# A change to a kernel

A Trainium2 kernel in Tile. Each change is traced through the code before it is run; then its result is given, and at the end why.

## The inputs

From the reference program:

~~~python
D_MODEL = 1024
BATCH = 1
SEQ = 1024
DEPTH = 1
ATTN_WIDTH = D_MODEL // 2
ATTN_HEAD_DIM = 64
N_ATTN_HEADS = ATTN_WIDTH // ATTN_HEAD_DIM
MLSTM_WIDTH = D_MODEL - ATTN_WIDTH
N_MLSTM_HEADS = 4
MLSTM_HEAD_DIM = MLSTM_WIDTH // N_MLSTM_HEADS
MLSTM_CHUNK = 64
CONV_WIDTH = 4
DILATED_PATTERNS = ((128, 1), (512, 4), (2048, 16))
ATTN_BLOCK = 128
ATTN_SCALE = ATTN_HEAD_DIM ** -0.5
D_FF = ((8 * D_MODEL // 3 + 255) // 256) * 256
N_MOD = 6
RMS_EPS = 1e-6
IN_SPLITS = (ATTN_WIDTH, ATTN_WIDTH, ATTN_WIDTH,
             MLSTM_WIDTH, MLSTM_WIDTH, MLSTM_WIDTH,
             MLSTM_WIDTH,
             N_MLSTM_HEADS, N_MLSTM_HEADS)
IN_COLS = sum(IN_SPLITS)
kernel_name = "hymba_dilated_attn_mlstm_adaln_block"
_drawn_inputs = setup_inputs
def setup_inputs(seed: int = 0) -> dict:
    key = jax.random.key(seed)
    ks = jax.random.split(key, 20)
    f32 = jnp.float32
    D = D_MODEL
    def nrm(k, shape, scale):
        return jax.random.normal(k, shape, f32) * scale
    b_ada = nrm(ks[15], (DEPTH, N_MOD * D), 0.02)
    gate_cols = jnp.zeros((N_MOD, D), f32).at[2].set(1.0).at[5].set(1.0).reshape(-1)
    b_ada = b_ada + gate_cols
    f_bias = jnp.linspace(3.0, 6.0, N_MLSTM_HEADS, dtype=f32)[None, :]
    return {
        "x": nrm(ks[0], (BATCH, SEQ, D), 1.0),
        "c": nrm(ks[1], (BATCH, D), 1.0),
        "g_mix": 1.0 + nrm(ks[2], (DEPTH, D), 0.02),
        "w_in": nrm(ks[3], (DEPTH, D, IN_COLS), D ** -0.5),
        "w_conv": nrm(ks[4], (DEPTH, CONV_WIDTH, 2 * MLSTM_WIDTH), CONV_WIDTH ** -0.5),
        "b_conv": nrm(ks[5], (DEPTH, 2 * MLSTM_WIDTH), 0.02),
        "b_igate": nrm(ks[6], (DEPTH, N_MLSTM_HEADS), 0.1),
        "b_fgate": f_bias + nrm(ks[7], (DEPTH, N_MLSTM_HEADS), 0.1),
        "q_norm_g": 1.0 + nrm(ks[8], (DEPTH, ATTN_HEAD_DIM), 0.02),
        "k_norm_g": 1.0 + nrm(ks[9], (DEPTH, ATTN_HEAD_DIM), 0.02),
        "mlstm_norm_g": 1.0 + nrm(ks[10], (DEPTH, MLSTM_WIDTH), 0.02),
        "w_out": nrm(ks[11], (DEPTH, D, D), D ** -0.5),
        "g_ffn": 1.0 + nrm(ks[12], (DEPTH, D), 0.02),
        "w_gate": nrm(ks[13], (DEPTH, D, D_FF), D ** -0.5),
        "w_up": nrm(ks[14], (DEPTH, D, D_FF), D ** -0.5),
        "w_down": nrm(ks[16], (DEPTH, D_FF, D), D_FF ** -0.5),
        "w_ada": nrm(ks[17], (DEPTH, D, N_MOD * D), 0.1 * D ** -0.5),
        "b_ada": b_ada,
    }
def setup_inputs(seed=0):
    import zlib
    import numpy as np
    out = dict(_drawn_inputs(seed))
    spreads = {}
    factors = {'g_mix': 4.175,
     'b_conv': 55.541,
     'b_igate': 200.0,
     'q_norm_g': 8.0,
     'k_norm_g': 8.0,
     'mlstm_norm_g': 18.813,
     'g_ffn': 4.129}
    for name, (base, spread) in spreads.items():
        noise = np.random.default_rng([zlib.crc32(name.encode()), seed]).standard_normal(out[name].shape)
        drawn = base * np.exp(spread * noise) if base else spread * noise
        out[name] = __import__('jax').numpy.asarray(drawn.astype(out[name].dtype))
    for name, factor in factors.items():
        out[name] = (out[name] * factor).astype(out[name].dtype)
    return out
~~~

## The kernel

This version passes the check below. Parts that the changes do not touch are left out, as marked.

~~~python
import math
from contextlib import ExitStack
import concourse.bass as bass
import concourse.tile as tile
from concourse import mybir
from concourse._compat import with_exitstack
from concourse.masks import make_identity
F32 = mybir.dt.float32
FR = mybir.dt.float32r
BF = mybir.dt.bfloat16
AF = mybir.ActivationFunctionType
OP = mybir.AluOpType
AX = mybir.AxisListType
P = 128
T = 1024
NT = T // P
D = 1024
ND = D // P
HALF = 512
DFF = 2816
NF = DFF // P
EPS = 1e-6
BIG = 1e30
SLAB = 1040
NSLAB = 39
NORM_ACT, POOL_SPLITS = 1, "c"
NS, NTH, AHEAD, DEPTH = 4, 3, 1, 1
LEAD, LATE, EARLY, PAUSE = 4, 2, 1, 6
NDVE, NPOOL, XLATE = (6,) * 8, (2,) * 8, 0
FETCH = "x0123 a0 x4567 w0 a1 w1 a234567"
LA, LB, LC = 3, 2, 6
L1, L1M, L2, L3 = 2.5, 1, 3, 1
LQ, LQ1, LQ2 = 0, 2, 4
WM, WA, WL, WQ, R2 = 180, 160, 42, 20, 0.8
GA = (0, 0, 2, 7, 10, 16, 20, 24)
PRE = 0
QSCALE = 64 ** -0.5
KSCALE = 128 ** -0.5
IN_GROUPS = ([("vm0", (5 * HALF,), 256), ("vm1", (5 * HALF + 256,), 264)]
             + [(f"c{j}", (3 * HALF + j * P,), P) for j in range(8)]
             + [(f"og{h}", (6 * HALF + h * P,), P) for h in range(4)]
             + [(f"qk{p}", (p * P, HALF + p * P), 256) for p in range(4)]
             + [(f"va{p}", (2 * HALF + p * 256,), 256) for p in range(2)])
PATTERNS = ((128, 1), (512, 4), (2048, 16))
@with_exitstack
def hymba_block(ctx, tc, x, vecs, gate_bias, w_in, w_out, w_gu, w_down, w_ada_m, w_ada, b_ada,
                mask_tab, causal_tab, onehot_tab, out, dbg=None):
    nc = tc.nc
    x, out, w_out, w_down = x[0], out[0], w_out[0], w_down[0]
    consts = ctx.enter_context(tc.tile_pool(name="consts", bufs=1))
    slabs = ctx.enter_context(tc.tile_pool(name="slabs", bufs=NSLAB))
    raws = ctx.enter_context(tc.tile_pool(name="raws", bufs=2))
    psum = ctx.enter_context(tc.tile_pool(name="psum", bufs=1, space=bass.MemoryType.PSUM))
    banks = {"g": 2, "s": 3, "t": 2, "v": 1}
    count = [0]
    lab = ['init']
    def slab(shape, dt=F32, p=P):
        count[0] += 1
        t = slabs.tile([p] + list(shape), dt, tag="slab", name=f"{lab[0]}_slab{count[0]}")
        return t
    def bank(tag, shape=(512,), p=P):
        count[0] += 1
        return psum.tile([p] + list(shape), F32, tag=tag, bufs=banks[tag], name=f"{lab[0]}_ps{tag}{count[0]}")
    def work(pool, tag, shape, dt=F32, bufs=1, p=P):
        count[0] += 1
        return pool.tile([p] + list(shape), dt, tag=tag, bufs=bufs, name=f"{lab[0]}_{tag}{count[0]}")
    def dump(name, ap):
        if dbg is not None and name in dbg:
            nc.sync.dma_start(dbg[name], ap)
    clock = [0.0]
    rate = {}
    def drive(*parts):
        live = [[n, g, c, 0.0] for n, g, c in parts]
        idle = 0
        while live:
            for it in sorted(live, key=lambda it: it[3] / it[2]):
                lab[0] = it[0]
                try:
                    got = next(it[1])
                except StopIteration:
                    live.remove(it)
                    break
                if got is not None:
                    it[3] += got * rate.get(it[0], 1)
                    clock[0] += got
                    idle = 0
                    break
            else:
                idle += 1
                clock[0] += 0.2
                assert idle < 200, "nothing can go on"
    def until(t):
        while clock[0] < t:
            yield None
    bg = []
    def tick(n=1):
        for _ in range(n):
            while bg:
                was = lab[0]
                lab[0] = "ada"
                try:
                    next(bg[0])
                    break
                except StopIteration:
                    bg.pop(0)
                finally:
                    lab[0] = was
    PS = {c: nc.gpsimd if c in POOL_SPLITS else nc.vector for c in "wcomv"}
    mm = nc.tensor.matmul
    def mm3(o, a, b, start, stop):
        mm(o, a[0], b[0], start=start, stop=False)
        mm(o, a[0], b[1], start=False, stop=False)
        mm(o, a[1], b[0], start=False, stop=stop)
    ident = consts.tile([P, P], F32, name="ident")
    make_identity(nc, ident)
    identb = consts.tile([P, P], BF, name="identb")
    make_identity(nc, identb)
    ones = consts.tile([P, P], F32, name="ones")
    nc.gpsimd.memset(ones, 1.0)
    mhalf = consts.tile([P, 1], F32, name="mhalf")
    nc.gpsimd.memset(mhalf, -0.5)
    def h_load(k):
        ada[k] = [slab([4, 2, P]) for _ in range(2)]
        for i in range(2):
            nc.sync.dma_start(ada[k][i], w_ada_m[k, :, i])
    def load_x(t):
        x_t[t] = slab([D])
        nc.sync.dma_start(x_t[t], x[t * P:(t + 1) * P, :])
    def load_vm0():
        i = len(wvm_raw)
        wvm_raw.append(raws.tile([P, 4, 256], F32, tag="raw", name=f"rawvm{i}"))
        nc.sync.dma_start(wvm_raw[i], w_in[:, i * 1024:i * 1024 + 1024].rearrange("p (k n) -> p k n", n=256))
# ... lines 133 to 137 left out
    fetch = {"x": lambda t: load_x(t), "a": lambda k: h_load(k), "w": lambda i: load_vm0()}
    for what in FETCH.split():
        for i in what[1:]:
            fetch[what[0]](int(i))
    gb_row = consts.tile([1, 8], F32, name="gb_row")
# ... lines 143 to 145 left out
    cols = consts.tile([P, P], F32, name="cols")
# ... lines 147 to 149 left out
    qg_c = consts.tile([P, 1], F32, name="qg_c")
    nc.vector.tensor_scalar(qg_c, cols[:, 116:117], -QSCALE, None, op0=OP.mult)
    kg_c = cols[:, 117:118]
    mgh_c = consts.tile([P, 4], F32, name="mgh_c")
    nc.vector.tensor_scalar(mgh_c, mg_c, 0.5, None, op0=OP.mult)
    sc1_m = consts.tile([P, ND], F32, name="sc1_m")
    nc.vector.tensor_scalar(sc1_m, b_ada_c[:, 8:16], 1.0, None, op0=OP.add)
    sc1_f = consts.tile([P, ND], F32, name="sc1_f")
    nc.vector.tensor_scalar(sc1_f, b_ada_c[:, 32:40], 1.0, None, op0=OP.add)
    th_c = consts.tile([P, ND], F32, name="th_c")
    nc.scalar.activation(th_c, c_c, AF.Tanh, scale=0.5)
    hc = consts.tile([P, ND], F32, name="hc")
    nc.vector.tensor_scalar(hc, c_c, 0.5, None, op0=OP.mult)
    cs = consts.tile([P, ND], F32, name="cs")
    nc.vector.scalar_tensor_tensor(cs, th_c, 1.0, hc, op0=OP.add, op1=OP.mult)
    def rstd(ssq, n, bufname):
        r = consts.tile([P, 1], F32, name=bufname)
        nc.gpsimd.tensor_scalar(r, ssq, 1.0 / n, EPS, op0=OP.mult, op1=OP.add)
        nc.gpsimd.tensor_tensor(r, r, mhalf, op=OP.pow)
        return r
    def row_norm(src, dst, tag):
        junk = work(spool, "junk", [D], bufs=2)
        ssq = consts.tile([P, 1], F32, name=f"ssq_{tag}")
        nc.scalar.activation(junk, src, AF.Square, accum_out=ssq)
        r = rstd(ssq, D, f"r_{tag}")
        nc.vector.tensor_scalar(dst, src, r, None, op0=OP.mult)
    spool_cm = tc.tile_pool(name='spool', bufs=1)
    spool = spool_cm.__enter__()
    def x_norm(hf):
        for t in range(4 * hf, 4 * hf + 4):
            row_norm(x_t[t], x_t[t], f"x{t}")
    def split(dst_h, dst_l, src, eng=None):
        nc.scalar.copy(dst_h, src)
        (eng or nc.vector).tensor_tensor(dst_l, src, dst_h.bitcast(F32), op=OP.subtract)
    def load_w(src, n, nk=ND, eng=None):
        per = min(nk, 1024 // n)
        raw = []
        def fetch(k0):
            kk = min(per, nk - k0)
            raw.append(raws.tile([P, kk, n], F32, tag="raw", name=f"{lab[0]}_raw{count[0]}_{k0}"))
            nc.sync.dma_start(raw[-1], src[:, k0 * n:(k0 + kk) * n].rearrange("p (k n) -> p k n", n=n))
        def finish():
            got = []
            for k0 in range(0, nk, per):
                if k0 // per >= len(raw):
                    fetch(k0)
                kk = min(per, nk - k0)
                h, l = slab([kk, n], FR), slab([kk, n], FR)
                split(h, l, raw[k0 // per], eng)
                got += [(h[:, j, :], l[:, j, :]) for j in range(kk)]
            return got
# ... lines 201 to 204 left out
    at = 0
# ... lines 206 to 208 left out
    def load_in(name, eng=None):
        at, n = w_in_at[name]
        return load_w(w_in[:, at:at + ND * n], n, eng=eng)
    hT = []
    mod = consts.tile([P, 2, ND], F32, name="mod")
    wvm = []
    lab[0] = 'start'
    def split_vm0():
        raw = wvm_raw[len(wvm) // 4]
        h, l = slab([4, 256], FR), slab([4, 256], FR)
        split(h, l, raw)
        wvm.extend((h[:, j, :], l[:, j, :]) for j in range(4))
    acc4 = [bank(tag, [2, 256]) for tag in ("g", "g", "s", "s")]
    def h_ada(k):
        acc = []
        for kt in range(NDVE[k] + NPOOL[k]):
            src = ada[k][kt // 4][:, kt % 4]
            c = cs[:, kt:kt + 1]
            if kt == 0:
                acc.append(work(spool, "a0", [2, P], bufs=4))
                nc.vector.tensor_scalar(acc[0], src, c, None, op0=OP.mult)
            elif kt < NDVE[k]:
                nc.vector.scalar_tensor_tensor(acc[0], src, c, acc[0], op0=OP.mult, op1=OP.add)
            else:
                nc.gpsimd.tensor_tensor(src, src, c[:, :, None].to_broadcast([P, 2, P]), op=OP.mult)
                if kt > NDVE[k]:
                    nc.gpsimd.tensor_tensor(src, src, acc[1], op=OP.add)
                    acc[1] = src
                else:
                    acc.append(src)
        part[k] = acc
    def h_mod(k):
        pm = bank("v", [2])
        for s in range(2):
            terms = [(ada[k][kt // 4][:, kt % 4, s, :], cs[:, kt:kt + 1]) for kt in range(NDVE[k] + NPOOL[k], ND)]
            terms += [(a[:, s, :], ones[:, 0:1]) for a in part[k]]
            for i, (u, c) in enumerate(terms):
                mm(pm[:, s:s + 1], u, c, start=i == 0, stop=i == len(terms) - 1)
        nc.vector.scalar_tensor_tensor(mod[:, 0, k:k + 1], pm[:, 0:1], sc1_m[:, k:k + 1], gmix_c[:, k:k + 1],
                                       op0=OP.add, op1=OP.mult)
        nc.vector.tensor_tensor(mod[:, 1, k:k + 1], pm[:, 1:2], b_ada_c[:, k:k + 1], op=OP.add)
    def h_t(k, hf):
        if len(hT) == k:
            hT.append([None, None])
        pt = bank("t", [4, P])
        for j in range(4):
            nc.tensor.transpose(pt[:, j, :], x_t[hf * 4 + j][:, k * P:(k + 1) * P], ident)
        hT[k][hf] = modulated(pt, mod, k, work(spool, "hw", [HALF], bufs=3))
    def modulated(pt, m, k, hw):
        nc.scalar.activation(hw, pt.rearrange("p a b -> p (a b)"), AF.Identity,
                             bias=m[:, 1, k:k + 1], scale=m[:, 0, k:k + 1])
        d = slab([2, HALF], FR)
        split(d[:, 0, :], d[:, 1, :], hw)
        return d
    def h_mm(k, hf):
        wh, wl = wvm[k]
        for t in range(4 * hf, 4 * hf + 4):
            st = [hT[k][t // 4][:, i, (t % 4) * P:(t % 4 + 1) * P] for i in range(2)]
            o = acc4[t // 2][:, t % 2, :]
            first, last = k == 0 and t % 2 == 0, k == ND - 1 and t % 2 == 1
            mm(o, st[0], wh, start=first, stop=False)
            mm(o, st[0], wl, start=False, stop=False)
            mm(o, st[1], wh, start=False, stop=last)
    part = {}
    first = []
    x_norm(0)
    h_ada(0)
    h_mod(0)
    if not XLATE:
        x_norm(1)
    split_vm0()
    h_ada(1)
    h_t(0, 0)
    if not XLATE:
        h_t(0, 1)
    for k in range(ND):
        if k + 2 < ND:
            h_ada(k + 2)
        if k + 1 < ND:
            h_mod(k + 1)
            h_t(k + 1, 0)
            if k >= XLATE:
                h_t(k + 1, 1)
        h_mm(k, 0)
        if k >= XLATE:
            h_mm(k, 1)
        if k + 1 == XLATE:
            x_norm(1)
            for i in range(k + 2):
                h_t(i, 1)
            for i in range(k + 1):
                h_mm(i, 1)
        if k == 1:
            split_vm0()
    vt = [[slab([4, 2, 130]) for _ in range(2)] for _ in range(2)]
    for hp in range(2):
        for hf in range(2):
            nc.gpsimd.memset(vt[hp][hf][:, :, :, 128:129], 1.0)
            nc.gpsimd.memset(vt[hp][hf][:, :, :, 129:130], 0.0)
    for b in range(4):
        nc.scalar.copy(vt[0][b // 2][:, 2 * (b % 2):2 * (b % 2) + 2, :, 0:128],
                       acc4[b].rearrange("p a (h d) -> p a h d", h=2))
    spool_cm.__exit__(None, None, None)
    def feat(w, hf):
        o = bank("g")
        for k in range(ND):
            mm3(o, w[k], [hT[k][hf][:, i, :] for i in range(2)], k == 0, k == ND - 1)
        return o
    def tok(o, w, t):
        for k in range(ND):
            mm3(o, [hT[k][t // 4][:, i, (t % 4) * P:(t % 4 + 1) * P] for i in range(2)], w[k], k == 0, k == ND - 1)
    def chain(items, early=False):
        n_all = len(items)
        fetched = {0: items[0][0]()}
        w = fetched[0]()
        if early and n_all > 1:
            fetched[1] = items[1][0]()
        for i, (_, n, body) in enumerate(items):
            after_this = i + 1 < n_all
            ready = None
            def prepare():
                if i + 1 not in fetched:
                    fetched[i + 1] = items[i + 1][0]()
                r = fetched[i + 1]()
                if early and i + 2 < n_all:
                    fetched[i + 2] = items[i + 2][0]()
                return r
            if early and after_this:
                ready = prepare()
            for j, cost in enumerate(body(w)):
                if after_this and i + 1 not in fetched and j >= n // LEAD:
                    fetched[i + 1] = items[i + 1][0]()
                if after_this and ready is None and j >= n - LATE:
                    ready = prepare()
                tick()
                yield cost
            if after_this:
                w = ready or prepare()
    gates = consts.tile([P, NT, 8], F32, name="gates")
    pg = bank("v", [8])
    mm(pg, ones[0:1, :], gb_row, start=True, stop=True)
    gbias = consts.tile([P, 8], F32, name="gbias")
    nc.vector.tensor_copy(gbias, pg)
    def vm1(w):
        for t in range(NT):
            o = bank("g", [264])
            tok(o, w, t)
            nc.scalar.copy(vt[1][t // 4][:, t % 4, :, 0:128], o[:, 0:256].rearrange("p (h d) -> p h d", h=2))
            nc.vector.tensor_tensor(gates[:, t, :], o[:, 256:264], gbias, op=OP.add)
            yield 2.7
    fl = lambda t: t.rearrange("p a b -> p (a b)")
    ml = {}
    def gate_seq(pool):
        small = lambda n, shape: consts.tile([P] + shape, F32, name=n)
# ... lines 363 to 379 left out
        for src, dst in ((gates, Aa), (lf, Bc)):
            for hf in range(2):
                pt = bank("t", [4, P], p=4)
                for j in range(4):
                    nc.tensor.transpose(pt[:, j, :], src[:, hf * 4 + j, 0:4], ident)
                nc.scalar.copy(dst[:, hf * 4:hf * 4 + 4, :], pt)
        yield 0.5
        M = slab([NT, P], p=4)
        zero = consts.tile([4, P], F32, name="zero")
# ... lines 389 to 391 left out
        RT = slab([NT, P])
# ... lines 393 to 395 left out
        Mp = consts.tile([4, NT + 1], F32, name="Mp")
# ... lines 397 to 405 left out
        nc.gpsimd.tensor_tensor(RT[96:100], Bc, M, op=OP.add)
        nM = slab([NT, P], FR, p=64)
        nc.gpsimd.memset(nM.bitcast(F32), 0.0)
        nc.vector.tensor_scalar(nM[0:4], M, -1.0, None, op0=OP.mult)
        nc.vector.scalar_tensor_tensor(nM[32:36], M, -1.0, nM[0:4].bitcast(F32), op0=OP.mult, op1=OP.subtract)
        dec = consts.tile([4, NT], F32, name="dec")
# ... lines 412 to 415 left out
        ohr = pool.tile([64, 4, P], FR, name="ohr")
        nc.vector.tensor_copy(ohr, oh)
        ca_f = consts.tile([P, P], F32, name="ca_f")
        nc.sync.dma_start(ca_f, causal_tab)
        ca_b = consts.tile([P, P], BF, name="ca_b")
        nc.vector.tensor_copy(ca_b, ca_f)
        pd = bank("v", [4, NT])
        for h in range(4):
            mm(pd[:, h, :], oh[0:4, h, :], dec, start=True, stop=True)
        decb = small("decb", [4, NT])
        nc.vector.tensor_copy(decb, pd)
        yield 0.3
        aT, wT, inT, eT = (small(n, [NT, 4]) for n in ("aT", "wT", "inT", "eT"))
        for hf in range(2):
            pt = bank("t", [4, P])
            for j in range(4):
                nc.tensor.transpose(pt[:, j, :], RT[:, hf * 4 + j, :], ident)
            sl = slice(hf * 4, hf * 4 + 4)
            nc.vector.tensor_copy(aT[:, sl, :], pt[:, :, 0:4])
            nc.scalar.activation(wT[:, sl, :], pt[:, :, 32:36], AF.Exp)
# ... lines 436 to 443 left out
    def ada_acc(sec, acc):
        for kt in range(ND):
            wa = slab([D])
            nc.sync.dma_start(wa, w_ada[0, kt * P:(kt + 1) * P, sec * D:(sec + 1) * D])
            if kt == 0:
                nc.vector.tensor_scalar(acc, wa, cs[:, 0:1], None, op0=OP.mult)
            else:
                nc.vector.scalar_tensor_tensor(acc, wa, cs[:, kt:kt + 1], acc, op0=OP.mult, op1=OP.add)
            yield
    gt = {}
    def pause(n):
        for _ in range(n):
            yield
    def ada_row(sec):
# ... lines 458 to 465 left out
        for hf in range(2):
            sl = slice(hf * HALF, hf * HALF + HALF)
            o = bank("v")
            mm(o, ones, acc[:, sl], start=True, stop=True)
            nc.scalar.copy(dst[:, sl], o)
    modf = consts.tile([P, 2, ND], F32, name="modf")
    def ada_cols():
        for i, sec in ((0, 4), (1, 3)):
# ... lines 474 to 478 left out
            for k in range(ND):
                mm(o[:, k:k + 1], acc[:, k * P:(k + 1) * P], ones[:, 0:1], start=True, stop=True)
            if i == 0:
                nc.vector.tensor_tensor(modf[:, 0, :], o, sc1_f, op=OP.add)
                nc.vector.tensor_tensor(modf[:, 0, :], modf[:, 0, :], gffn_c, op=OP.mult)
            else:
                nc.vector.tensor_tensor(modf[:, 1, :], o, b_ada_c[:, 24:32], op=OP.add)
    mix = [None] * ND
    def conv_body(pool, h, part):
        chunk = 4 * part + h
        def body(w):
# ... lines 490 to 495 left out
            for hf in range(2):
                o = feat(w, hf)
                o0 = hf * HALF
                nc.scalar.copy(cr[:, 3 + o0:3 + o0 + HALF], o)
                y = dst[hf][:, part, :]
                nc.scalar.activation(y, cr[:, o0 + 3:o0 + 3 + HALF], AF.Identity, bias=bconv_c[:, chunk:chunk + 1],
                                     scale=tap(3))
                for j in range(3):
                    nc.vector.scalar_tensor_tensor(y, cr[:, o0 + j:o0 + j + HALF], tap(j), y,
                                                   op0=OP.mult, op1=OP.add)
                th = work(pool, "cth", [HALF], bufs=2)
                nc.scalar.activation(th, y, AF.Tanh, scale=0.5)
                nc.vector.scalar_tensor_tensor(y, th, 1.0, y, op0=OP.add, op1=OP.mult)
                yield 5.2
        return lambda: load_in(f"c{chunk}", PS["c"]), 2, body
    def og_body(h):
        def body(w):
            sgm[h] = sg = slab([T])
            for hf in range(2):
                o = feat(w, hf)
                sl = slice(hf * HALF, hf * HALF + HALF)
                nc.scalar.activation(sg[:, sl], o, AF.Tanh, scale=0.5)
                nc.vector.tensor_scalar(sg[:, sl], sg[:, sl], 1.0, mgh_c[:, h:h + 1], op0=OP.add, op1=OP.mult)
                yield 5.2
        return lambda: load_in(f"og{h}", PS["c"]), 2, body
    qkm, sgm = {}, {}
    def m_items(pool, h):
        return [conv_body(pool, h, 0), conv_body(pool, h, 1), og_body(h)]
    def mlstm(pool, h):
        while h not in sgm or "eT" not in ml:
            yield None
        qk, sg = qkm[h], sgm[h]
        nM, ohr, ca_b, aT, wT, inT, eT, decb = (ml[n] for n in ("nM", "ohr", "ca_b", "aT", "wT", "inT", "eT", "decb"))
        state = None
        for hf in range(2):
            q = [qk[hf][:, 0, j * P:(j + 1) * P] for j in range(4)]
# ... lines 532 to 534 left out
            pdm = bank("s")
            sl = slice(hf * HALF, hf * HALF + HALF)
            mm(pdm, ohr[:, h, :], fl(nM)[:, sl], start=True, stop=False)
            mm(pdm, identb, ca_b[:, None, :].to_broadcast([P, 4, P]), start=False, stop=True)
            dt = work(pool, "dt", [4, P], bufs=2)
            for j in range(4):
                nc.scalar.activation(dt[:, j, :], pdm[:, j * P:(j + 1) * P], AF.Exp, bias=aT[:, c0 + j, h:h + 1])
            ps = bank("s", [4, P])
            for j in range(4):
                mm(ps[:, j, :], k[j], q[j], start=True, stop=True)
            sd = work(pool, "sd", [4, P], bufs=2)
            nc.vector.tensor_tensor(sd, ps, dt, op=OP.mult)
            pk = bank("t", [4, P])
            for j in range(4):
                nc.tensor.transpose(pk[:, j, :], k[j], ident)
            kt = work(pool, "kt", [4, P], bufs=2)
            nc.scalar.copy(kt, pk)
            wv = work(pool, "wv", [4, 130], bufs=2)
            nc.gpsimd.tensor_tensor(wv, v, wT[:, c0:c0 + 4, h:h + 1].to_broadcast([P, 4, 130]), op=OP.mult)
            yield 1.8
            yield from until(clock[0] + LA)
            num = work(pool, "num", [4, 130], bufs=2)
            for j2 in range(2):
                pu = bank("s", [2, 130])
                js = (2 * j2, 2 * j2 + 1)
                for i, j in enumerate(js):
                    if c0 + j < NT - 1:
                        mm(pu[:, i, :], kt[:, j, :], wv[:, j, :], start=True, stop=True)
                p1 = bank("s", [2, 130])
                for i, j in enumerate(js):
                    mm(p1[:, i, :], sd[:, j, :], v[:, j, :], start=True, stop=True)
                p2 = bank("v", [2, 130])
                an = work(pool, "an", [2, 130], bufs=2)
                yield 0.9
                yield from until(clock[0] + LB)
                for i, j in enumerate(js):
                    cc = c0 + j
                    if cc > 0:
                        mm(p2[:, i, :], q[j], state, start=True, stop=True)
                        nc.scalar.activation(an[:, i, :], p2[:, i, :], AF.Copy, scale=inT[:, cc, h:h + 1])
                    else:
                        nc.gpsimd.memset(an[:, i, :], 0.0)
                    if cc < NT - 1:
                        new = work(pool, "st", [130], bufs=3)
                        if cc == 0:
                            nc.vector.tensor_copy(new, pu[:, i, :])
                        else:
                            nc.vector.scalar_tensor_tensor(new, state, decb[:, h, cc:cc + 1], pu[:, i, :],
                                                           op0=OP.mult, op1=OP.add)
                        state = new
                nc.vector.tensor_tensor(num[:, 2 * j2:2 * j2 + 2, :], p1, an, op=OP.add)
                yield 0.4
            den, ssq, r2 = (work(pool, n, [4, 1], bufs=2) for n in ("den", "ssq", "r2"))
            nq = num[:, :, 128:129]
            nc.vector.scalar_tensor_tensor(den, nq, -1.0, nq, op0=OP.mult, op1=OP.max)
            nc.vector.tensor_tensor(den, den, eT[:, c0:c0 + 4, h:h + 1], op=OP.max)
            nc.vector.reciprocal(den, den)
            hn = work(pool, "hn", [4, P], bufs=2)
            for j in range(4):
                nc.scalar.activation(hn[:, j, :], num[:, j, 0:128], AF.Square, accum_out=ssq[:, j, :])
# ... lines 595 to 603 left out
    def mlstm_out():
        for _ in range(8):
            while not turned:
                yield None
            h, hf, hn, at = turned.pop(0)
            yield from until(at)
            sl = slice(hf * HALF, hf * HALF + HALF)
            if hf == 0:
                mix[4 + h] = slab([T])
            po = bank("t", [4, P])
            for j in range(4):
                nc.tensor.transpose(po[:, j, :], hn[:, j, :], ident)
            nc.vector.tensor_tensor(mix[4 + h][:, sl], fl(po), sgm[h][:, sl], op=OP.mult)
            yield 0.5
    raw_qk, raw_v, qkn, vhl = {}, {}, {}, {}
    def tok_body(name, raws_, key, hfs=(0, 1)):
        def body(w):
            for hf in hfs:
                raw = slab([4, 256])
                for b in range(2):
                    o = bank("g", [2, 256])
                    for i in range(2):
                        tok(o[:, i, :], w, hf * 4 + b * 2 + i)
                    nc.scalar.copy(raw[:, 2 * b:2 * b + 2, :], o)
                    if b:
                        raws_[key, hf] = raw
                    yield 5.2
        return lambda: load_in(name, PS["w"]), 2 * len(hfs), body
    def qk_norm(pool, p, hf):
        while (p, hf) not in raw_qk:
            yield None
        raw = raw_qk[p, hf]
        sq = slab([4, 256])
        nc.scalar.activation(sq, raw, AF.Square)
        yield 0.02
        yield from until(clock[0] + LQ1)
        ss = work(pool, "ss", [16], bufs=2)
        nc.vector.tensor_reduce(ss, sq.rearrange("p a (h d) -> p (a h) d", d=64), axis=AX.X, op=OP.add)
        nc.gpsimd.tensor_scalar(ss, ss, 1.0 / 64, EPS, op0=OP.mult, op1=OP.add)
        nc.gpsimd.tensor_tensor(ss, ss, mhalf.to_broadcast([P, 16]), op=OP.pow)
        yield 0.02
        yield from until(clock[0] + LQ2)
        rv = raw.rearrange("p a (h d) -> p (a h) d", d=64)
        nc.vector.tensor_tensor(rv, rv, ss[:, :, None].to_broadcast([P, 16, 64]), op=OP.mult)
        yield 0.05
        yield from until(clock[0] + LQ)
        out_ = []
        for i, g in enumerate((qg_c, kg_c)):
            dst = slab([2, HALF], FR)
            out_.append(dst)
            pt = bank("t", [4, P])
            for j in range(4):
                nc.tensor.transpose(pt[:, j, :], raw[:, j, i * P:(i + 1) * P], ident)
            pf = fl(pt)
            nc.scalar.activation(dst[:, 0, :], pf, AF.Copy, scale=g)
            nc.vector.scalar_tensor_tensor(dst[:, 1, :], pf, g, dst[:, 0, :].bitcast(F32),
                                           op0=OP.mult, op1=OP.subtract)
            yield 0.5
        qkn[p, hf] = tuple(out_)
    def v_split(pp, hf):
        while (pp, hf) not in raw_v:
            yield None
        vh, vl = slab([4, 256], FR), slab([4, 256], FR)
        split(vh, vl, raw_v[pp, hf], PS['v'])
        vhl[pp, hf] = (vh, vl)
        yield 0.05
    def attention(pool, units):
        flight, state, open_ = [], {}, {}
        def scores(p, m, e):
            q = qkn[p, m // 2][0]
            k = [qkn[p, i][1] for i in range(m // 2 + 1)]
            r = slice(e * 64, e * 64 + 64)
            probs = []
            both = work(pool, "s", [2, HALF], bufs=NS) if m < 2 else None
            for qt in (2 * m, 2 * m + 1):
                n = (qt + 1) * P
                s = both[:, qt % 2, :] if m < 2 else work(pool, "s", [T], bufs=NS)
                mins = work(pool, "mins", [2], bufs=6)
                qs = [q[r, i, (qt % 4) * P:(qt % 4 + 1) * P] for i in range(2)]
                for ch in range((n + 511) // 512):
                    w = min(512, n - ch * 512)
                    o = bank("s")
                    mm3(o[:, 0:w], qs, [k[ch][r, i, 0:w] for i in range(2)], True, True)
                    b0 = 896 - P * qt + ch * 512
                    nc.vector.tensor_tensor_reduce(s[:, ch * 512:ch * 512 + w], o[:, 0:w], btab[:, b0:b0 + w],
                                                   1.0, 3e38, OP.add, OP.min, mins[:, ch:ch + 1])
                if n > 512:
                    nc.vector.tensor_tensor(mins[:, 0:1], mins[:, 0:1], mins[:, 1:2], op=OP.min)
                z = work(pool, "z", [1], bufs=6)
                nc.scalar.activation(s[:, 0:n], s[:, 0:n], AF.Exp, bias=mins[:, 0:1], scale=-1.0, accum_out=z)
                nc.vector.reciprocal(z, z)
                if qt % 2 == NORM_ACT:
                    nc.scalar.activation(s[:, 0:n], s[:, 0:n], AF.Copy, scale=z)
                else:
                    nc.vector.tensor_scalar(s[:, 0:n], s[:, 0:n], z, None, op0=OP.mult)
                probs.append(s)
            return probs
        def turn(m, probs, j0):
            lastp = j0 == 2 * m
            blocks = [(j, i) for j in range(2) for i in range(2) if not (lastp and j and not i)]
            pt = bank("t", [4, P])
            for b, (j, i) in enumerate(blocks):
                nc.tensor.transpose(pt[:, b, :], probs[i][:, (j0 + j) * P:(j0 + j + 1) * P], ident)
            th = work(pool, "th", [HALF], FR, bufs=NTH)
            tl = work(pool, "tl", [HALF], FR, bufs=NTH)
            n = len(blocks) * P
            split(th[:, 0:n], tl[:, 0:n], fl(pt)[:, 0:n])
            return th, tl
        def value(p, m, e, j0, t, pv):
            v = [vhl[p // 2, i] for i in range(m // 2 + 1)]
            vc = slice((p % 2) * P, (p % 2) * P + P)
            for j in range(2):
                kb = j0 + j
                st = [v[kb // 4][i][:, kb % 4, vc] for i in range(2)]
                short = j0 == 2 * m and j
                mm3(pv[:, e, P if short else 0:256], st, [h[:, j * 256:j * 256 + (P if short else 256)] for h in t],
                    kb == 0, kb == 2 * m + 1)
        held, nxt = [0], [0]
        size = lambda u: 1 if units[u][1] < 2 else 2
        def ahead(u):
            while nxt[0] < len(units) and nxt[0] <= u + AHEAD and held[0] + size(nxt[0]) <= NS:
                p, m, e = units[nxt[0]]
                if (p, m // 2) not in qkn:
                    return
                state[nxt[0]] = scores(p, m, e)
                open_[nxt[0]] = clock[0]
                held[0] += size(nxt[0])
                nxt[0] += 1
                yield 0.62 * (m + 0.75)
        pending = []
        pv = [None]
        def finish_one():
            u, j0, t, at = pending.pop(0)
            p, m, e = units[u]
            yield from until(at + L2)
            if j0 == 0 and e == 0:
                yield from until(open_.get("pv", 0) + L3)
                pv[0] = bank("v", [2, 256])
            value(p, m, e, j0, t, pv[0])
            if j0 == 2 * m:
                units_done[0] += 1
                if e == 1:
                    if mix[p] is None:
                        mix[p] = slab([T])
                    for ee in range(2):
                        r = slice(ee * 64, ee * 64 + 64)
                        nc.scalar.copy(mix[p][r, m * 256:(m + 1) * 256], pv[0][r, ee, :])
                    open_["pv"] = clock[0]
                    if m % 2:
                        done.add((p, m // 2))
            yield 0.5 if j0 == 2 * m else 0.64
        for u, (p, m, e) in enumerate(units):
            for j0 in range(0, 2 * m + 1, 2):
                yield from ahead(u)
                while u not in state or (p // 2, m // 2) not in vhl:
                    if pending:
                        yield from finish_one()
                    else:
                        yield None
                    yield from ahead(u)
                yield from until(open_[u] + L1 + L1M * m)
                t = turn(m, state[u], j0)
                if j0 == 2 * m:
                    held[0] -= size(u)
                    del state[u]
                pending.append((u, j0, t, clock[0]))
                yield 0.43
                while len(pending) > DEPTH:
                    yield from finish_one()
        while pending:
            yield from finish_one()
    done = set()
    def when(n):
        while units_done[0] < n:
            yield None
    units_done = [0]
    xm = [None] * NT
    def w_out_load(ks):
        def load():
            raw = []
            for kk in ks:
                raw.append(raws.tile([P, D], F32, tag="raw", name=f"rawo{kk}"))
                nc.sync.dma_start(raw[-1], w_out[kk * P:(kk + 1) * P, :])
                nc.gpsimd.tensor_tensor(raw[-1], raw[-1], gt[2], op=OP.mult)
            def finish():
                ws = {}
                for kk, r in zip(ks, raw):
                    h, l = slab([D], FR), slab([D], FR)
                    split(h, l, r, PS['o'])
                    ws[kk] = (h, l)
                return ws
            return finish
        return load
    def mix_split(kk, hf):
        d = slab([2, HALF], FR)
        split(d[:, 0, :], d[:, 1, :], mix[kk][:, hf * HALF:(hf + 1) * HALF], PS['m'])
        return d
    def w_out_tiles(ks, ws, hf, first):
        mx = {kk: mix_split(kk, hf) for kk in ks}
        for t in range(4 * hf, 4 * hf + 4):
            if first:
                xm[t] = slab([D])
                nc.sync.dma_start(xm[t], x[t * P:(t + 1) * P, :])
            ts = slice((t % 4) * P, (t % 4) * P + P)
            for ch in range(2):
                sl = slice(ch * HALF, ch * HALF + HALF)
                o = bank("g")
                for kk in ks:
                    mm3(o, [mx[kk][:, i, ts] for i in range(2)], [ws[kk][i][:, sl] for i in range(2)],
                        kk == ks[0], kk == ks[-1])
                nc.vector.tensor_tensor(xm[t][:, sl], o, xm[t][:, sl], op=OP.add)
            yield t
    def need(n):
        while not all(v in done for v in n):
            yield None
    kept = {}
    def w_out_body(ks, hfs, first, wait):
        def body(ws):
            rate["mm"] = R2
            kept.update(ws)
            yield from need(wait)
            for hf in hfs:
                for _ in w_out_tiles(ks, ws, hf, first):
                    yield 1.3 * len(ks)
            if len(hfs) == 2:
                for k in ks:
                    del kept[k]
        return w_out_load(ks), 4 * len(hfs), body
    h2T = [[None] * 2 for _ in range(ND)]
    def normed(t):
        n = slab([D])
        ssq = consts.tile([P, 1], F32, name=f"ssq_m{t}")
        nc.scalar.activation(n, xm[t], AF.Square, accum_out=ssq)
        r = rstd(ssq, D, f"r_m{t}")
        nc.vector.tensor_scalar(n, xm[t], r, None, op0=OP.mult)
        return n
    def h2_half(hf, xn):
        for k in range(ND):
            pt = bank("t", [4, P])
            for j in range(4):
                nc.tensor.transpose(pt[:, j, :], xn[j][:, k * P:(k + 1) * P], ident)
            h2T[k][hf] = modulated(pt, modf, k, slab([HALF]))
            yield 0.45
    def last_out(ks, ws, hf, wait, filler=()):
        yield from need(wait)
        xn = []
        for t in w_out_tiles(ks, ws, hf, False):
            xn.append(normed(t))
            yield 1.3 * len(ks)
        for g in filler:
            yield from g
        yield from h2_half(hf, xn)
    prods, wgu = {}, {}
    def gate_up(f, hf):
        res = []
        for i, tag in enumerate("gs"):
            o = bank(tag)
            for k in range(ND):
                mm3(o, wgu[f][i][k], [h2T[k][hf][:, j, :] for j in range(2)], k == 0, k == ND - 1)
            res.append(o)
            yield 5.2
        sp = slab([2, HALF])
        nc.scalar.activation(sp[:, 0, :], res[0], AF.Silu)
        nc.vector.tensor_tensor(sp[:, 1, :], res[1], sp[:, 0, :], op=OP.mult)
        prods[f, hf] = d = slab([2, HALF], FR)
        split(d[:, 0, :], d[:, 1, :], sp[:, 1, :])
    def load_gu(f):
        wgu[f] = [load_w(w_gu[f, :, i], P)() for i in range(2)]
    def load_down(pool, fs):
        wd = []
        for f in fs:
            raw = raws.tile([P, D], F32, tag="raw", name=f"rawd{f}")
            nc.sync.dma_start(raw, w_down[f * P:(f + 1) * P, :])
            nc.gpsimd.tensor_tensor(raw, raw, gt[5], op=OP.mult)
            h, l = work(pool, "wd", [D], FR, bufs=4), work(pool, "wd", [D], FR, bufs=4)
            split(h, l, raw)
            wd.append((h, l))
        return wd
    def down(fs, wd, final):
        for t in range(NT):
            for hf in range(2):
                sl = slice(hf * HALF, hf * HALF + HALF)
                o = bank("ttv"[(2 * t + hf) % 3])
                for i, f in enumerate(fs):
                    pt = prods[f, t // 4]
                    ts = slice((t % 4) * P, (t % 4 + 1) * P)
                    mm3(o, (pt[:, 0, ts], pt[:, 1, ts]), (wd[i][0][:, sl], wd[i][1][:, sl]),
                        i == 0, i == len(fs) - 1)
                nc.vector.tensor_tensor(xm[t][:, sl], o, xm[t][:, sl], op=OP.add)
                if final:
                    nc.sync.dma_start(out[t * P:(t + 1) * P, sl], xm[t][:, sl])
    def run(label, gen):
        lab[0] = label
        for _ in gen:
            pass
    def after(*gens):
        for g in gens:
            yield from g
    def rest(ws):
        for _ in w_out_tiles([6, 7], ws, 1, False):
            yield 2.6
    def tail():
        ws = w_out_load([2, 3])()()
        kept.update(ws)
        w67 = {k: kept.pop(k) for k in (6, 7)}
        yield from last_out([2, 3], ws, 0, ((2, 0), (3, 0)), (rest(w67),))
        for f in range(PRE):
            load_gu(f)
            yield from gate_up(f, 0)
        load_gu(PRE)
        all4 = [0, 1, 2, 3]
        yield from last_out(all4, {k: kept.pop(k) for k in all4}, 1, tuple((p, 1) for p in range(4)),
                            (gate_up(PRE, 0),))
    with tc.tile_pool(name="mwork", bufs=1) as pool:
        drive(("vm2", chain([(lambda: load_in("vm1"), 8, vm1)]), 21))
        bg.append(ada_cols())
        items = [it for h in range(4) for it in m_items(pool, h)]
        items += [tok_body("qk0", raw_qk, 0), tok_body("va0", raw_v, 0)]
        drive(("min", chain(items, EARLY), 165),
              ("ml", after(gate_seq(pool), *[mlstm(pool, h) for h in range(4)]), WL), ("mo", mlstm_out(), 4))
    tick(99)
    dump("hm", mix[5])
    with tc.tile_pool(name="awork", bufs=1) as pool:
        btab = pool.tile([P, T], F32, name="btab")
# ... lines 928 to 931 left out
        early = [tok_body(n, d, i, (hf,)) for hf in range(2)
                 for n, d, i in (("qk1", raw_qk, 1), ("qk2", raw_qk, 2), ("va1", raw_v, 1), ("qk3", raw_qk, 3))]
        items = early + [w_out_body([4, 5], (0, 1), True, ()), w_out_body([6, 7], (0,), False, ()),
                         w_out_body([0, 1], (0,), False, ((0, 0), (1, 0)))]
# ... lines 936 to 939 left out
        att = [attention(pool, [(p, 2 * hf + m, e) for hf in range(2) for p in range(4) for m in range(2) for e in range(2)])]
        drive(("mm", after(chain(items), tail()), WM), ("at", after(*att), WA), ("qn", after(*pre), WQ))
        tick(99)
    with tc.tile_pool(name="fwork", bufs=1) as pool:
        for f in range(NF):
            if (f, 0) not in prods:
                run("gu", gate_up(f, 0))
            if f + 1 < NF and f + 1 not in wgu:
                lab[0] = "gu"
                load_gu(f + 1)
# ... lines 950 to 953 left out
            elif f:
                run("dn", down((f - 2, f - 1), wd, False) or ())
        run("dn", down((NF - 2, NF - 1), wd, True) or ())
_OUTS = [((1, T, D), 'float32')]
def _tables():
    import numpy as np
    d = np.arange(P)[:, None] + 896 - np.arange(T)[None, :]
    mult = sum(((d >= 0) & (d <= win) & (d % dil == 0)).astype(np.int64) for win, dil in PATTERNS)
    tab = np.where(mult > 0, -np.log(np.maximum(mult, 1)), BIG).astype(np.float32)
    s = np.arange(P)
    causal = np.where(s[:, None] > s[None, :], -BIG, 0.0).astype(np.float32)
    onehot = np.zeros((64, 4, P), np.float32)
    for h in range(4):
        onehot[[h, 32 + h], h] = 1.0
    return {"mask_tab": tab, "causal_tab": causal, "onehot_tab": onehot}
def _layout(a):
# ... lines 970 to 972 left out
    at = 0
# ... lines 974 to 978 left out
    def tiles(w, n):
        k, m = w.shape
        return np.ascontiguousarray(w.reshape(k // P, P, m // n, n).transpose(2, 1, 0, 3)).reshape(m // n, P, -1)
    w_in = a["w_in"][0]
    groups = []
    for name, starts, n in IN_GROUPS:
        m = n if len(starts) == 1 else n // len(starts)
        if name == "vm1":
            w = np.concatenate([w_in[:, starts[0]:starts[0] + 256], w_in[:, 7 * HALF:]], axis=1)
# ... lines 988 to 998 left out
def kernel(**inputs):
# ... lines 1000 to 1007 left out
    for name, a in named.items():
        arrays[f"in_{name}_dram"] = a
        args.append(nc.dram_tensor(f"in_{name}_dram", a.shape, _mybir.dt.from_np(a.dtype), kind="ExternalInput").ap())
    for i, (shape, dtype) in enumerate(_OUTS):
        dt = _mybir.dt.from_np(_np.dtype(dtype))
        args.append(nc.dram_tensor(f"out_{i}_dram", shape, dt, kind="ExternalOutput").ap())
# ... lines 1014 to 1019 left out
~~~

## The check

Each version is built for the chip and then run in the instruction-level simulator with its race detector on. The run must end, and the outputs must be finite and agree with the reference within bounds. A version can fail by a data race, a semaphore race, a deadlock, NaN or inf, wrong values, a read of memory that it has not written, or a refusal by the build. The simulator fills memory that was never written with NaN and refuses most reads of bytes that still belong to an earlier tile. Tile gives a tile its slot at its first write; tiles of one tag take their slots in the order in which the code first writes them, while other ready work may be reordered; a deadlock over slots is found when the kernel is built.

## Change 1, to the kernel above

~~~diff
--- before.py
+++ after.py
@@ -26,8 +26,8 @@
 NORM_ACT, POOL_SPLITS = 1, "c"
 NS, NTH, AHEAD, DEPTH = 4, 3, 1, 1
 LEAD, LATE, EARLY, PAUSE = 4, 2, 1, 6
-NDVE, NPOOL, XLATE = (6,) * 8, (2,) * 8, 0
-FETCH = "x0123 a0 x4567 w0 a1 w1 a234567"
+NDVE, NPOOL, XLATE = (6,) * 8, (2,) * 8, 1
+FETCH = "x01 a0 x23 w0 a1 x4567 w1 a234567"
 LA, LB, LC = 3, 2, 6
 L1, L1M, L2, L3 = 2.5, 1, 3, 1
 LQ, LQ1, LQ2 = 0, 2, 4
@@ -270,7 +270,6 @@
             mm(o, st[0], wl, start=False, stop=False)
             mm(o, st[1], wh, start=False, stop=last)
     part = {}
-    first = []
     x_norm(0)
     h_ada(0)
     h_mod(0)
@@ -663,9 +662,11 @@
     def v_split(pp, hf):
         while (pp, hf) not in raw_v:
             yield None
-        vh, vl = slab([4, 256], FR), slab([4, 256], FR)
-        split(vh, vl, raw_v[pp, hf], PS['v'])
-        vhl[pp, hf] = (vh, vl)
+        raw = raw_v[pp, hf].rearrange("p a (h d) -> p a h d", d=64)
+        for i in range(2):
+            v = slab([4, 2, P], FR)
+            split(v[:, :, :, 0:64], v[:, :, :, 64:128], raw[:, :, 2 * i:2 * i + 2, :], PS['v'])
+            vhl[2 * pp + i, hf] = v
         yield 0.05
     def attention(pool, units):
         flight, state, open_ = [], {}, {}
@@ -710,14 +711,14 @@
             split(th[:, 0:n], tl[:, 0:n], fl(pt)[:, 0:n])
             return th, tl
         def value(p, m, e, j0, t, pv):
-            v = [vhl[p // 2, i] for i in range(m // 2 + 1)]
-            vc = slice((p % 2) * P, (p % 2) * P + P)
+            v = [vhl[p, i] for i in range(m // 2 + 1)]
             for j in range(2):
                 kb = j0 + j
-                st = [v[kb // 4][i][:, kb % 4, vc] for i in range(2)]
                 short = j0 == 2 * m and j
-                mm3(pv[:, e, P if short else 0:256], st, [h[:, j * 256:j * 256 + (P if short else 256)] for h in t],
-                    kb == 0, kb == 2 * m + 1)
+                for i, h in enumerate(t):
+                    mm(pv[:, e, P if short else 0:256], v[kb // 4][:, kb % 4, e, :],
+                       h[:, j * 256:j * 256 + (P if short else 256)],
+                       start=kb == 0 and i == 0, stop=kb == 2 * m + 1 and i == 1)
         held, nxt = [0], [0]
         size = lambda u: 1 if units[u][1] < 2 else 2
         def ahead(u):
@@ -745,17 +746,19 @@
                 if e == 1:
                     if mix[p] is None:
                         mix[p] = slab([T])
+                    low = work(pool, "low", [2, 256], bufs=1, p=64)
+                    nc.scalar.copy(low, pv[0][64:128])
                     for ee in range(2):
-                        r = slice(ee * 64, ee * 64 + 64)
-                        nc.scalar.copy(mix[p][r, m * 256:(m + 1) * 256], pv[0][r, ee, :])
+                        nc.vector.tensor_tensor(mix[p][ee * 64:ee * 64 + 64, m * 256:(m + 1) * 256],
+                                                pv[0][0:64, ee, :], low[:, ee, :], op=OP.add)
                     open_["pv"] = clock[0]
                     if m % 2:
                         done.add((p, m // 2))
-            yield 0.5 if j0 == 2 * m else 0.64
+            yield 0.33 if j0 == 2 * m else 0.43
         for u, (p, m, e) in enumerate(units):
             for j0 in range(0, 2 * m + 1, 2):
                 yield from ahead(u)
-                while u not in state or (p // 2, m // 2) not in vhl:
+                while u not in state or (p, m // 2) not in vhl:
                     if pending:
                         yield from finish_one()
                     else:
~~~

### Trace

1. Hunks in order.
- Constants: `XLATE` 0 to 1, `FETCH` reordered (slab tag, raw tag, sync DMA order).
- `first = []` deleted.
- `v_split`: two slabs `[4, 2, P]` FR per (pp, hf), keyed `(2 * pp + i, hf)`.
- `value`: 128-column stationary `v[kb // 4][:, kb % 4, e, :]`, two matmuls instead of three, same bank `pv` (tag v).
- `finish_one`: new tag `low`, `[64, 2, 256]` F32, bufs 1; a ScalarE copy and two VectorE adds into `mix[p]`; smaller yields.
- Loop guard: key `(p, m // 2)`.

2. `FETCH`. Does every tile still load once? x01, x23 and x4567 give x0..x7; a0, a1 and a234567 give eight; w0, w1 give two raws for two slots. `FETCH` uses 8 + 16 = 24 of the 39 slabs. `load_vm0` ignores its digit and numbers by `len(wvm_raw)`, so w0 then w1 stay 0, 1. Nothing is lost.

3. `XLATE = 1`, by hand. Before the loop: `x_norm(0)`, `h_ada(0)`, `h_mod(0)`, `split_vm0()`, `h_ada(1)`, `h_t(0, 0)`; both guarded calls are skipped.
- k=0: `h_ada(2)`, `h_mod(1)`, `h_t(1, 0)`, `h_mm(0, 0)`; then `k + 1 == XLATE`: `x_norm(1)`, `h_t(0, 1)`, `h_t(1, 1)`, `h_mm(0, 1)`.
- k=1: `h_t(2, 0)`, `h_t(2, 1)`, `h_mm(1, 0)`, `h_mm(1, 1)`, then the second `split_vm0`.
- k=4: `h_t(5, ·)`, `h_mm(4, ·)` using `wvm[4]`, present since k=1.
- k=7: no more `h_t`; `h_mm(7, 0)`, `h_mm(7, 1)`.
Every `hT[k][hf]` is filled before its matmul, and none twice. x4..x7 are normalised before `h_t(0, 1)`, the first read.

4. Do the late halves break accumulation in `acc4`? Tokens 0..3 use banks 0 and 1, tokens 4..7 banks 2 and 3. In each bank the k=0, t even matmul has start, and t odd comes after it without start. The Trainium skill's PSUM page says a first_mm matmul clears the bits of the whole bank in the quadrants it writes, and a matmul on clear bits overwrites; it also states that TensorE matmuls start and complete in program order. Thus t odd overwrites, then adds. Halves never share a bank, so the postponed start cannot clear a live group.

5. Slab order at the start. `rows` and the 24 `FETCH` loads, then 2 (`split_vm0`), `h_t(0,0)` 28, `h_t(1,0)` 29, `h_t(0,1)` 30, `h_t(1,1)` 31, `h_t(2,·)` 32–33, `split_vm0` 34–35, `h_t(3,·)` 37, `h_t(4,·)` 39, `h_t(5,·)` 41, up to 45. Can number 40 get a slot? The two slabs of `ada[0]` are last read in `h_mod(0)`, those of `ada[1]` in `h_mod(1)`, both far earlier. `h_mod` reads `part[k]`, whose second entry lies in the ada slab, and that too is finished. Six more are required and ten or more are free by then.

6. The small pool `spool`: tag `a0` has 4 slots and at most three partial sums live (k, k+1, k+2); `hw` rotates through 3 with each reader in the following `split`. The order of `h_ada` and `h_mod` is unchanged. `first` occurs in printed code only as a local in `h_mm` and as a parameter, so its removal unbinds nothing visible.

7. `v_split`. `raw` is `[128, 4, 4, 64]`; for i=0 heads 0, 1, for i=1 heads 2, 3. Each `v` holds 4 × 2 × 128 = 1024 of 1040 floats: columns 0:64 high, 64:128 low. ScalarE writes the high part, VectorE subtracts into the low part; shapes are `[128, 4, 2, 64]` on all operands, three free dimensions, which fits the three 3-D patterns that the VectorE operand page names for tensor_tensor. Both inputs start at partition 0. The bitcast is 4 bytes to 4. Every element a matmul reads is written.

8. Do keys match? Old columns for pair p, head e: `(p % 2) * 128 + e * 64`; new: head index 2i + e with i = p % 2, the same 64 columns. The key `2 * pp + i` equals p. `value` reads `vhl[p, 0..m // 2]`, the guard tests `(p, m // 2)`, and the earlier half was required by earlier units of the same p. Closed by the `while u not in state or (p, m // 2) not in vhl` line.

9. `value`. m=0, j0=0: kb=0 not short, th with start then tl, columns 0:256; kb=1 short, columns 128:256, moving columns 256:384, stop on tl. m=3, last j0=6: kb=6 full, kb=7 short, stop on tl. A middle trip, m=1, j0=0: kb=0 start, kb=1 full, no flags. Rows 0:64 collect high·(th+tl), rows 64:128 low·(th+tl). Does e=1's start damage e=0? It clears bits, not data, and `pending` is popped in order, so e=0's group is finished by then.

10. Evacuation. `nc.scalar.copy(low, pv[0][64:128])` reads PSUM partitions 64..127 and writes SBUF 0..63, both `[64, 2, 256]`. The adds take `pv[0][0:64, ee, :]` (PSUM) and `low[:, ee, :]` (SBUF, partition 0) into partitions 0 or 64 of `mix[p]`. Only one input is PSUM, as the PSUM page demands, and both inputs start at quadrant 0; the printed `nM[32:36]` write also moves partitions on VectorE. Could ScalarE and VectorE meet in the bank? The add reads `low`, so it is ordered after the copy; the quadrants also differ. `low` is refilled only after both adds release it. High plus low of head ee gives precisely the former rows ee*64.

11. Space. awork: btab 4096, s 16384, th and tl 12288, mins/z/ss about 512, low 2048: 35328. slabs 39 × 4160 = 162240, raws 8192. Sum 205760, leaving about 7,000 of about 212,800 for consts. Printed consts: ident, identb, ones, cols 1792; gates, gbias, zero, ca_f, ca_b 1568; aT..eT and decb 640; small ones about 1600 with 32-byte padding; near 5600. Parts of `gate_seq` are left out, so the total stays open, with positive slack on printed lines. mwork, at the same level, has dt, sd, kt, hn, cth 20480, wv, num 8320, an, st 3744, ohr 2048, small 192: 34784 before its left-out tiles. So the peak grows by 544 bytes at most over it.

12. Scheduling. The smaller yields move attention relatively ahead in `drive` (partly left out). Attention takes slabs only for `mix[p]`, and its slabs per (pp, hf) remain two, with the even pair's now free sooner. Nothing printed makes it wait on later-written slabs; `idle < 200` concerns waits that are still satisfied.

13. Forecast: no fault follows from the printed lines. The riskiest new access is the partition-shifted copy into `low` with its adds, closed by the tensor_tensor that reads `low`; remaining doubt is SBUF space and reordered slab use. A pass is expected.

Verdict before the run: it passes the check (chance of passing: 84 in 100).

### Result

The version passed the check.

## Why change 1 passed

A near version was refused by the build:

~~~text
AssertionError: tensor_tensor: in0 and in1 cannot both be in PSUM; an instruction reads at most one non-scalar input from PSUM (copy one to SBUF first)
  line 79, in drive: got = next(it[1])
  line 902, in after: yield from g
  line 773, in attention: yield from finish_one()
  line 750, in finish_one: nc.vector.tensor_tensor(mix[p][ee * 64:ee * 64 + 64, m * 256:(m + 1) * 256],
~~~

From that version to this one:

~~~diff
--- before.py
+++ after.py
@@ -747,7 +747,9 @@
                     if mix[p] is None:
                         mix[p] = slab([T])
+                    low = work(pool, "low", [2, 256], bufs=1, p=64)
+                    nc.scalar.copy(low, pv[0][64:128])
                     for ee in range(2):
                         nc.vector.tensor_tensor(mix[p][ee * 64:ee * 64 + 64, m * 256:(m + 1) * 256],
-                                                pv[0][0:64, ee, :], pv[0][64:128, ee, :], op=OP.add)
+                                                pv[0][0:64, ee, :], low[:, ee, :], op=OP.add)
                     open_["pv"] = clock[0]
                     if m % 2:
~~~

The change puts high and low parts of `v` into one 128-column stationary, so each head's result lies in `pv[0]` as two partial sums: rows 0:64 from the high part, rows 64:128 from the low. They must be added, and both lie in PSUM. The easiest place to break was that add.

`nc.scalar.copy(low, pv[0][64:128])` moves the lower half to SBUF first, so `tensor_tensor` takes `pv[0][0:64, ee, :]` from PSUM and `low[:, ee, :]` from SBUF. The add reads `low`, which orders it after the copy.

The near version passed `pv[0][64:128, ee, :]` directly. Its message names this `tensor_tensor` and the rule: `in0 and in1 cannot both be in PSUM`. The Trainium skill's PSUM page states the same limit for VectorE and adds that the chip would read the second input as zeros without an error. There the low part of `v` would be lost silently (not run).

The other risk, `XLATE = 1`, holds: tokens 4..7 use banks 2 and 3 only, and `h_t(0, 1)` and `h_t(1, 1)` run before `h_mm(0, 1)`.

The trace in hindsight. The forecast was right. Step 10 decided it: it found that only one input of the add lies in PSUM and that the add follows the copy through `low`.

Step 10's "precisely the former rows" is false: `mm3` summed three products, and the new loop also adds low times `tl`, four in all.

Step 6's "at most three partial sums live (k, k+1, k+2)" is a loose bound: in the order of the code `h_mod(k)` comes before `h_ada(k + 2)`, so two are live, and four slots hold either count. Step 5's "The two slabs of `ada[0]` are last read in `h_mod(0)`" is false for the first slab: its last read is in `h_ada(0)`, and `h_mod(0)` reads only the second, through `part[0]`; both are still free in time.

The space sums in step 11 rest on left-out lines of `gate_seq` and of the `awork` block. Step 12's "`drive` (partly left out)" is false: `drive` is printed whole, and what is left out is the definition of `pre`, one of the parts that it runs. The pass settles both doubts for the build and the simulator.

To carry over. When a change makes VectorE combine two halves of a PSUM tile, check that at most one tensor input is in PSUM and that the other was first copied to SBUF by an instruction the combine depends on.
